# A change to a kernel

A Trainium2 kernel in raw Bass. Each change is traced through the code before it is run; then its result is given, and at the end why.

## The inputs

From the reference program:

~~~python
D_MODEL = 1024
BATCH = 1
SEQ = 512
DEPTH = 2
N_MIXERS = 2
N_A = (DEPTH + N_MIXERS - 1) // N_MIXERS
N_B = DEPTH // N_MIXERS
RWKV_HEAD = 64
RWKV_HEADS = D_MODEL // RWKV_HEAD
D_DECAY_LORA = max(32, int(round(1.8 * D_MODEL ** 0.5 / 32)) * 32)
D_AAA_LORA = max(32, int(round(1.8 * D_MODEL ** 0.5 / 32)) * 32)
D_MV_LORA = max(32, int(round(1.3 * D_MODEL ** 0.5 / 32)) * 32)
D_GATE_LORA = max(32, int(round(0.6 * D_MODEL ** 0.8 / 32)) * 32)
GN_EPS = RWKV_HEAD * 1e-5
ATT_HEADS = 16
ATT_HEAD_DIM = D_MODEL // ATT_HEADS
KV_LATENT = 128
IDX_HEADS = 8
IDX_DIM = 64
TOPK_MAX = 256
TOPK_DIV = 4
Q_BLOCK = 128
DSA_PROJ = ATT_HEADS * ATT_HEAD_DIM + KV_LATENT + IDX_HEADS * IDX_DIM + IDX_DIM + IDX_HEADS
REL_BUCKETS = 32
REL_MAX_DIST = 128
FFN_HIDDEN = -(-8 * D_MODEL // (3 * 256)) * 256
DEEPNORM_ALPHA = (2 * DEPTH) ** 0.25
DEEPNORM_BETA = (8 * DEPTH) ** -0.25
LN_EPS = 1e-5
DEPTH_2 = 1
HEAD_DIM = 64
N_HEADS_NSA = 8
N_KV_NSA = 2
N_HEADS_FOX = 8
def setup_inputs(seed=0):
    out = dict(first_inputs(seed))
    for name, value in second_inputs(seed + 1).items():
        if name != "x":
            out[name + "_2"] = value
    return out
def setup_inputs(seed=0):
    import zlib
    import numpy as np
    out = dict(_drawn_inputs(seed))
    spreads = {}
    factors = {'rwkv_w1': 8.0,
     'rwkv_w2': 8.0,
     'rwkv_a1': 4.354,
     'rwkv_a2': 4.32,
     'rwkv_k_k': 8.0,
     'rwkv_k_a': 6.0,
     'rwkv_lnx_g': 8.0,
     'rwkv_lnx_b': 5.192,
     'dsa_kv_norm': 6.871,
     'q_norm_nsa_2': 4.349,
     'k_norm_cmp_2': 7.334,
     'k_norm_slc_2': 7.906,
     'k_norm_win_2': 7.759,
     'cmp_pos_k_2': 8.0,
     'cmp_pos_v_2': 5.118,
     'q_norm_fox_2': 3.458,
     'k_norm_fox_2': 3.029,
     'ffn2_norm_2': 4.147,
     'ple_gate_norm_2': 26.316,
     'ple_norm_2': 10.834}
    for name, (base, spread) in spreads.items():
        noise = np.random.default_rng([zlib.crc32(name.encode()), seed]).standard_normal(out[name].shape)
        drawn = base * np.exp(spread * noise) if base else spread * noise
        out[name] = jnp.asarray(drawn.astype(out[name].dtype))
    for name, factor in factors.items():
        out[name] = (out[name] * factor).astype(out[name].dtype)
    return out
~~~

## The kernel

This version passes the check below. Parts that the changes do not touch are left out, as marked.

~~~python
import math
from contextlib import ExitStack
import numpy as np
import concourse.bass as bass
from concourse import mybir
P = 128
T = 512
D = 1024
KT = D // P
HID = 2816
HT = HID // P
CH = 64
NCH = T // CH
HD = 64
QT = T // P
SLOTS = (28 * P, 24 * P)
ALPHA = 4.0 ** 0.25
# ... lines 18 to 31 left out
    at, out = 0, {}
    for name, width in parts:
# ... lines 34 to 42 left out
VC = columns(("ada_b", 96), ("ln_g", 32), ("ln_b", 32), ("mu", 48), ("pair", 56), ("ffn1", KT),
# ... lines 44 to 47 left out
    def __init__(self, sem, names, base=0):
        self.sem, self.names, self.next, self.base = sem, list(names), 0, base
        self.index = {n: k + 1 for k, n in enumerate(self.names)}
        assert len(self.index) == len(self.names)
    def enter(self, eng, less=0):
        eng.sem_inc(self.sem, len(self.names) - less)
    def step(self, name):
        assert self.names[self.next % len(self.names)] == name, (self.names[self.next % len(self.names)], name)
        self.next += 1
        return self.sem, 1
    def __call__(self, name, turn=0, before=0):
        return self.sem, self.base + turn * len(self.names) + (len(self.names) * (1 - before) + self.index[name])
class Marks:
    def __init__(self, sem, order):
        self.sem, self.order, self.next = sem, order, 0
        self.index = {name: k + 1 for k, name in enumerate(order)}
        assert len(self.index) == len(order)
    def step(self, name, turn):
        assert self.order[self.next] == (name, turn), (self.order[self.next], name, turn)
        self.next += 1
        return self.sem, 1
# ... lines 69 to 82 stand in the diff
        def sem(name):
            return ctx.enter_context(nc.semaphore(name))
        def keep(name, shape, scope=ctx, dtype=F32):
            return scope.enter_context(nc.sbuf_tensor(name, shape, dtype))
        def steps(name, names):
            return Steps(sem(name), names)
        in_turn = {}
        def steps_again(name, names, turns=1):
# ... lines 91 to 96 stand in the diff
        def alone(eng):
# ... lines 98 to 102 left out
        square, squares_total = keep("tile_squares", [P, 2, T]), keep("squares_total", [P, T])[:, :]
        def twin(name, shape, scope=ctx):
            with ExitStack() as same_place:
                rounded = keep(f"{name}_rounded", shape, same_place, F32R)
            return keep(name, shape, scope), rounded
        slot, slot_rounded = zip(*[twin(f"weights{s}", [P, SLOTS[s]]) for s in range(2)])
        ps = ctx.enter_context(nc.psum_tensor("psum", [P, 8, T], F32))
# ... lines 110 to 119 left out
        SH1, SC1, GT1, SH2, SC2, GT2 = range(6)
# ... lines 121 to 124 left out
            def __init__(self, s, n, who, name):
                self.s, self.base, self.who, self.name = s, planned[s], who, name
                self.before = last_use[s]
                planned[s] += n
                last_use[s] = (who, name, n - 1)
                self.arrival = filled[s], 16
            def slot(self, src):
                return slot[self.s][:, 0:src.shape[-1]]
            def vacated(self, k=None):
                return reached(*self.before) if k is None else self.who(self.name, k, 1)
            def arrived(self, k=0):
                return filled[self.s], k * 16 + 16 * (self.base + 1)
        def wtile(s, k, rows=P, width=P, at=0):
            return slot[s][0:rows, at + k * width:at + (k + 1) * width]
        def row(name, k):
            return d[name][bass.ds(k, 1), :, :].rearrange("a p n -> (a p) n")
        def mm(out, lhsT, rhs, start=True, stop=True):
            return nc.tensor.matmul(out, lhsT, rhs, start=start, stop=stop)
# ... lines 143 to 147 left out
        def phase(**engines):
            for name, program in engines.items():
                programs[name].append(program)
        tables_in = sem("tables_in")
        x_in = [sem(f"x{q}_in") for q in range(4)]
# ... lines 153 to 155 left out
        ADA_FIRST, ADA_TURN = 2 * KT, (12 - 2) * KT // (D // P)
# ... lines 157 to 162 left out
                                                  op1=ALU.add, accum_out=inner[:, j:j + 1])
# ... lines 164 to 171 stand in the diff
            pool_done = steps("mix_pool", [f"own v{j}" for j in range(KT)])
            dve_done = steps("mix_dve", ["kept"] + [n for j in range(KT + 1) for n in [f"{m}{j}" for m in ("inner", "shift", "scale", "kept shift", "kept scale")
# ... lines 174 to 275 left out
            def pe(pe):
                pe_done.enter(pe)
                pe.wait_ge(*act_done("columns"))
                for j in range(KT + 2):
# ... lines 280 to 297 left out
                    for bank, a, b in ((6, 128, 256), (7, 256, 288)):
# ... lines 299 to 320 stand in the diff
                pairs[n] = x[:, q, :].rearrange("p (c n) -> p c n", n=CH)
# ... lines 322 to 325 left out
            cump, kka, yg, ysum = fl["cump"], fl["kka"], fl["yg"], fl["ysum"]
            y, ysq, yn = (by_chunk(flat[n]) for n in ("y", "ysq", "yn"))
            gates, bonuses = (fl["g"], x[:, 2, :]), (fl["bv"], x[:, 3, :])
# ... lines 329 to 351 left out
            DV = (["A0e", "A0", "A1", "X0", "bonus", "Y1", "Nab", "Nrb", "-y var", "ada0", "Y2", "-y rstd", "-yn", "ada1", "+cum", "+cump", "+ka",
                   "Y3", "+kk0", "ada2", "ada3", "Nak", "Nrk", "Y4", "ada4", "ada5", "+nrm max", "+nrm rec", "Y5", "ada6", "ada7",
                   "+kk", "+kka", "+key", "M0", "S0", "R0", "S1", "+rkr", "M1", "S2", "R1", "ada8", "S3", "ada9", "ada bias", "S4", "S5", "S6"])
            PO = ["XT0", "A2", "A3", "A4", "-y bonus", "-y out", "A5", "+a", "+b", "+r", "+k"]
            pe_did = Marks(sem("rec_pe"), order(["k", "w", "a", "r", "nsum", "v", "nrm", "g", "bonus sum"], PE))
# ... lines 357 to 362 stand in the diff
            last_use[1] = (dve_did, f"ada{ADA_TURN - 1}", N - 1)
            def cell(banks, c, n=CH, of=NCH):
                at = c % of // 2 * n
# ... lines 366 to 383 left out
            def sp(sp):
# ... lines 385 to 394 left out
                for i in range(N):
                    for j in range(ADA_TURN):
# ... lines 397 to 405 left out
                            values(i + 1)
# ... lines 407 to 412 stand in the diff
                pool.wait_ge(once_in, 16)
                pool.wait_ge(tables_in, 32)
                tt = nc.gpsimd.tensor_tensor
                def inputs(p):
# ... lines 417 to 422 left out
                    tt(pairs["b"][:, :, :], by_chunk(flat["kka"]), by_chunk(flat["Winv"]), ALU.mult).then_inc(*pool_did.step("b", p))
                    pool.wait_ge(*act_did("r", p))
                    tt(sides[p % 2][:, :, CH:2 * CH], by_chunk(flat["r"]), by_chunk(flat["Wt"]), ALU.mult).then_inc(*pool_did.step("r", p))
                    pool.wait_ge(*dve_did("key", p))
# ... lines 427 to 432 stand in the diff
                def outputs(i):
# ... lines 434 to 440 stand in the diff
                    pool.wait_ge(*pool_did("XT0", i))
# ... lines 442 to 460 stand in the diff
                copy = nc.scalar.activation
                def decay_and_rate(p):
                    act.wait_ge(*pe_did("w", p))
                    copy(fl["sig"], ps[:, 4, :], ACT.Sigmoid, bias=pv(p, W0)).then_inc(*act_did.step("sig", p))
# ... lines 465 to 488 left out
                def v_input(p):
                    act.wait_ge(*pe_did("v", p))
                    if p:
                        act.wait_ge(*dve_did("bonus", p - 1))
# ... lines 493 to 498 stand in the diff
                def deviation(i):
                    act.wait_ge(*dve_did("y var", i))
                    copy(st[:, STD, :], st[:, SUM, :], ACT.Sqrt, bias=const("gn_eps"), scale=1.0 / HD).then_inc(*act_did.step("y std", i))
# ... lines 502 to 507 stand in the diff
                    if i:
                        centered(i - 1)
                    act.wait_ge(*pe_did("v tok", i))
                    copy(grid(v_tok[:, :, :]), cells((0, 1)), ACT.Copy).then_inc(*act_did.step("v tok", i))
# ... lines 512 to 542 left out
                    copy(grid(pairs["k_tok"]), cells((6, 7)), ACT.Copy).then_inc(*act_did.step("k tok", i))
# ... lines 544 to 561 stand in the diff
                dve.wait_ge(tables_in, 32)
# ... lines 563 to 581 left out
                    nc.vector.tensor_tensor_scan(fl["cum"], cmask("reset"), fl["sig"], 0.0, ALU.mult, ALU.add).then_inc(*dve_did.step("cum", p))
# ... lines 583 to 702 left out
                for i in range(N):
# ... lines 704 to 709 stand in the diff
                dve.wait_ge(modulated, 4)
# ... lines 711 to 721 stand in the diff
                    mm(ps[:, 4, :], wtile(0, 16, HD), lora["w"][0:HD, :]).then_inc(*pe_did.step("w", p))
                    mm(ps[:, 5, :], wtile(0, 17)[HD:P, :], lora["a"][HD:P, :]).then_inc(*pe_did.step("a", p))
                def norm_sums(p):
                    pe.wait_ge(*act_did("kk sq", p))
# ... lines 726 to 738 left out
                    mm(ps[:, 3, :], wtile(0, 26), lora["g0"][:, :], True, False)
                    mm(ps[:, 3, :], wtile(0, 27), lora["g1"][:, :], False, True).then_inc(*pe_did.step("g", p))
# ... lines 741 to 744 left out
                def feature_major(i):
                    pe.wait_ge(*dve_did("yn", i))
                    for c in range(NCH):
                        last = each_head(bank(5)[:, c, :], yn[:, c, :], eye)
                    last.then_inc(*pe_did.step("y fm", i))
# ... lines 750 to 916 left out
# ... lines 917 to 925 stand in the diff
                self.mean, self.source, self.gain, self.later, self.roots = mean, source, gain, later, roots
                self.dve = (steps_again if source is None and later is None else steps)(
# ... lines 928 to 1032 left out
        class TwoRoots:
# ... lines 1034 to 1125 left out
            def update(self, dve, did, j, half, product):
# ... lines 1127 to 1138 left out
                dve.wait_ge(*did(f"second{j}"))
                nc.vector.tensor_tensor(x[:, j, :], x[:, j, :], self.scaled[1], ALU.add).then_inc(*did.step(f"sum{j}"))
            def add(self, pool, did):
# ... lines 1142 to 1199 stand in the diff
            full = keep(f"{name}_in", [P, 2, T], scope) if parts and whole is None else None
# ... lines 1201 to 1315 left out
        def rms_norm(name, scope, source, ready, gains, out, between=None, units=None, bank=5, later=None, whole=None, beside=None):
# ... lines 1317 to 1391 left out
        class Split:
            def __init__(self, name, scope, tiles=HT // 2):
                self.hi = [keep(f"{name}_hi{u}", [P, tiles * P], scope, F32R) for u in range(2)]
                self.lo = [keep(f"{name}_lo{u}", [P, tiles * P], scope, F32R) for u in range(2)]
        def split_hi(sp_, s, u, width):
            return nc.scalar.activation(sp_.hi[u][:, 0:width], slot[s][:, u * width:(u + 1) * width], ACT.Copy)
        def split_lo(sp_, s, u, width, eng=nc.vector):
            return eng.tensor_tensor(sp_.lo[u][:, 0:width], slot[s][:, u * width:(u + 1) * width],
                                           sp_.hi[u][:, 0:width].bitcast(F32), ALU.subtract)
        def three_passes(out, sp_, u, k, source, first, final):
            hi, lo = sp_.hi[u][:, k * P:(k + 1) * P], sp_.lo[u][:, k * P:(k + 1) * P]
            mm(out, hi, source[0], first, False)
            mm(out, hi, source[1], False, False)
            return mm(out, lo, source[0], False, final)
# ... lines 1406 to 1412 stand in the diff
                    part(eng, u)
            def first_hi(self, act, u):
                if u == 0:
                    act.wait_ge(*self.loads[0].arrived(0))
                split_hi(self.split, 0, u, self.width).then_inc(*self.hi_split.step())
            def first_lo(self, eng, u):
                eng.wait_ge(*self.hi_split.unit(0, 0, u))
                split_lo(self.split, 0, u, self.width, eng).then_inc(*self.lo_split.step())
        def silu_tiles(name, scope):
            return [keep(f"{name}_{n}", [P, 2, T], scope) for n in ("silu", "full")]
        def gated(halves, own, source, hid, ready, following, later=None):
# ... lines 1424 to 1575 left out
        def split_project(halves, stream, source, ready, factor, x_ready, units_free=None, into=None, gain=None, later=None, following=None, roots=None):
# ... lines 1577 to 1656 left out
            phase(sp=sp, pe=pe, act=act, dve=dve)
# ... lines 1658 to 1663 stand in the diff
            name = halves.name
            hid = parts_of(f"{name}_hidden", scope, HT)
            own = own or silu_tiles(name, scope)
            down = Halves(f"{name}_down", halves.split, HT, KT // 2)
            done = gated(halves, own, source, hid, ready, down, later)
            return split_project(down, f"{name}_out", [(hid[0][:, k, :], hid[1][:, k, :]) for k in range(HT)], done, factor, x_ready, into=into,
                                 gain=gain, later=later)
        def split_project_alone(name, split, source, ready, units_free, factor, x_ready=()):
# ... lines 1672 to 1677 left out
        def paired_attention(name, scope, units, out, ready, made=None, masks_made=None, over=(), small=None, ending=None, probs=None):
# ... lines 1679 to 1796 left out
            def dve(dve):
                if made is not None:
                    made.dve(dve, 0, TR)
                for t in range(-1, N + 5):
# ... lines 1801 to 1848 left out
                    if parts and t >= 4 and t - 4 < N and last[t - 4]:
                        i = units[t - 4]["pair"]
                        dve.wait_ge(out_hi, p0 + i + 1)
                        nc.vector.tensor_tensor(out[1][:, i, :], ps[:, O + i % 2, :], out[0][:, i, :].bitcast(F32),
                                                ALU.subtract).then_inc(out_lo, 1)
            phase(pe=pe, act=act, dve=dve)
            done = lambda name, turn=0: (out_lo, pairs) if parts else (out_hi, p0 + pairs)
# ... lines 1856 to 1865 stand in the diff
# ... lines 1866 to 2004 left out
                def step(name, bank, k):
                    last = three_of(ps[:, bank, :], weight(name, k), (h[0][:, k, :], h[1][:, k, :]), k == 0, k == KT - 1)
                    if k == KT - 1:
                        last.then_inc(*pe_done.step(name))
# ... lines 2009 to 2191 left out
                def act(act, i, bank):
                    act.wait_ge(KeysAndValues.keys_made, i + 1)
                    nc.scalar.activation(made_keys[:, i % 3, :], ps[:, bank, :], ACT.Copy).then_inc(KeysAndValues.keys_copied, 1)
                @staticmethod
                def dve(dve, i, bank):
                    dve.wait_ge(KeysAndValues.values_made, i + 1)
                    nc.vector.tensor_copy(made_vals[:, i % 3, :], ps[:, bank + 1, :]).then_inc(KeysAndValues.values_copied, 1)
# ... lines 2199 to 2236 left out
                def sp(sp):
                    sp.wait_ge(*self.load.vacated())
                    sp.dma_start(self.load.slot(row("mix_0", 0)), row("mix_0", 0)).then_inc(*self.load.arrival)
# ... lines 2240 to 2252 left out
            def split_hi(self, act, n):
                nc.scalar.activation(self.hi[n][:, 0:D], self.raw(n), ACT.Copy).then_inc(*self.act_did.step(f"hi{n}"))
# ... lines 2255 to 2322 left out
            def pool(pool):
                pool.wait_ge(*reached(*branch[0]))
                nc.gpsimd.memset(kcmp[:, :], 0.0).then_inc(zeroed, 1)
                nc.gpsimd.memset(vcmp[:, :], 0.0).then_inc(zeroed, 1)
                nc.gpsimd.memset(z[:, 4, :], 1.0).then_inc(zeroed, 1)
# ... lines 2328 to 2509 left out
                nc.vector.tensor_tensor_scan(c2[:, 0, :], z[:, 4, :], z[:, 0, :], 0.0, ALU.mult, ALU.add).then_inc(*dve_done.step("cum"))
# ... lines 2511 to 2518 left out
        def head_inputs(scope, h, cc, ready, split, weights, early):
# ... lines 2520 to 2602 left out
            def split_hi(act, name, i):
                if i:
                    act.wait_ge(*pe_done(name, i - 1))
                act.wait_ge(*(n_load if name == "nq" else f_load).arrived(i))
# ... lines 2607 to 2613 stand in the diff
                    act.wait_ge(*pe_done(name, i))
                    nc.scalar.activation(sq[name][:, :], ps[:, bank, :], ACT.Square).then_inc(*act_done.step(f"{name} sq", i))
# ... lines 2616 to 2621 left out
                def value_weights(n):
                    act.wait_ge(*pe_done(("nq", "fq")[n], N - 1))
                    act.wait_ge(*v_loads[n].arrived())
                    for m in range(2):
                        at = slot[1 - n][:, m * D:(m + 1) * D]
                        last = nc.scalar.activation(parts[("nq", "fq")[n]][m], at, ACT.Copy)
# ... lines 2628 to 2633 stand in the diff
                    square("nq", NQ, i)
# ... lines 2635 to 2782 left out
        def gated_embedding(scope, source, split, sums, made, free):
# ... lines 2784 to 2869 left out
            def dve(dve):
# ... lines 2871 to 2885 left out
                for j in range(KT):
# ... lines 2887 to 2903 left out
# ... lines 2904 to 2916 stand in the diff
            with ExitStack() as scope:
                branch, x_ready = layer_norm("ln00", scope, 0, 0, summed, (0, SH2, SC2, source), units)
            with ExitStack() as scope:
                summed = feed_forward(units, scope, source, branch, (0, GT2), x_ready)
# ... lines 2921 to 3028 left out
    own, by = s % CH, np.arange(CH)[None, :]
# ... lines 3030 to 3041 left out
    half = HD // 8
# ... lines 3043 to 3045 left out
    for part in range(2):
# ... lines 3047 to 3067 left out
def kernel(**inputs):
# ... lines 3069 to 3071 left out
    def tiles(w):
        k, m = w.shape
        return w.reshape(k // P, P, m // P, P).transpose(2, 1, 0, 3).reshape(m // P, P, (k // P) * P)
# ... lines 3075 to 3080 left out
    def feature_major(v):
        return np.ascontiguousarray(v.reshape(T, -1, P).transpose(2, 1, 0))
# ... lines 3083 to 3105 left out
    second = [tiles(pad(w, P)) for w in (a["rwkv_w2"][0], np.concatenate([np.zeros_like(a["rwkv_a2"][0]), a["rwkv_a2"][0]]),
                                         a["rwkv_g2"][0][:P], a["rwkv_g2"][0][P:])]
    r, k, v = (tiles(a["rwkv_w_rkv"][0, m]) for m in range(3))
    d["rwkv"] = np.concatenate([k, r] + second[:2] + [v] + second[2:], 2)
    d["rwkv_out"] = tiles(a["rwkv_w_out"][0])
# ... lines 3111 to 3129 left out
    qa, kc, vc, ks, vs, kw, vw, ga, qf, kf, vf, fl = np.split(a["w_in_2"][0], np.cumsum(sizes)[:-1], 1)
# ... lines 3131 to 3146 left out
    nc = bacc.Bacc("TRN2", target_bir_lowering=False, num_devices=1)
# ... lines 3148 to 3153 stand in the diff
    build(nc, t)
    got = run_bass_kernel_spmd(nc, [d], core_ids=[0]).results[0]["out_features"]
    return np.ascontiguousarray(got.transpose(2, 1, 0)).reshape(1, T, D)
~~~

## The check

Each version is built for the chip and then run in the instruction-level simulator with its race detector on. The run must end, and the outputs must be finite and agree with the reference within bounds. A version can fail by a data race, a semaphore race, a deadlock, NaN or inf, wrong values, a read of memory that it has not written, or a refusal by the build. The simulator fills memory that was never written with NaN and refuses most reads of bytes that still belong to an earlier tile. The race detector takes semaphore waits and drains, with what follows from them, as order. Queue order serves between TensorE's matmuls and transposes, except in the row-tile case below; on another engine it does not order a compute instruction's write after an earlier compute instruction's read, whatever the distance. It also counts as data races, when nothing orders them, two engines on one PSUM bank and 32-partition quadrant, reads included; two matmuls from different row tiles of one tiling mode into one bank and quadrant; and two Pool instructions in which different Q7 cores both read or both write the same 16 partitions, the cores being counted from each operand's start partition. A wait on an engine's compute instruction covers its earlier compute instructions. Most reads of SBUF or PSUM bytes last written under another tensor's name are refused, padding included.

## Change 1, to the kernel above

~~~diff
--- before.py
+++ after.py
@@ -69,14 +69,14 @@
     def __call__(self, name, turn=0, before=0):
         return self.sem, self.index[name, turn - before]
 class Units:
-    def __init__(self, sem):
-        self.sem = sem
+    def __init__(self, sem, base=0):
+        self.sem, self.base = sem, base
     def step(self):
         return self.sem, 1
     def unit(self, turn, s, u):
-        return self.sem, turn * 4 + (2 * s + u + 1)
+        return self.sem, self.base + turn * 4 + (2 * s + u + 1)
     def __call__(self, s, turn, before=0):
-        return self.sem, turn * 4 + (2 * s + 2 - 4 * before)
+        return self.sem, self.base + turn * 4 + (2 * s + 2 - 4 * before)
 def build(nc, d):
     ctx = ExitStack()
     with ctx:
@@ -91,6 +91,10 @@
             s, base = in_turn.get(name) or (sem(name), 0)
             in_turn[name] = s, base + (turns + 1) * len(names)
             return Steps(s, names, base)
+        def units_again(name, turns):
+            s, base = in_turn.get(name) or (sem(name), 0)
+            in_turn[name] = s, base + 4 * turns
+            return Units(s, base)
         waited = sem("waited")
         def reached(who, name, turn=0):
             return who(name, turn)
@@ -164,8 +168,12 @@
         MIX = ["r", "k", "v", "w", "a", "g"]
         def time_mix_inputs(scope, hin):
             h = hin[:, :, 1:T + 1]
-            xs = {m: keep(f"mixed_{m}", [P, KT, T], scope) for m in "rkv"}
-            lora = {m: keep(f"lora_{m}", [P, T], scope) for m in ("w", "a", "g0", "g1")}
+            xs, mixed_lo = {}, {}
+            for m in "rk":
+                xs[m], mixed_lo[m] = twin(f"mixed_{m}", [P, KT, T], scope)
+            xs["v"] = keep("mixed_v", [P, KT, T], scope)
+            lora = {m: keep(f"lora_{m}", [P, T], scope) for m in ("wa", "g0", "g1")}
+            lora["w"] = lora["a"] = lora["wa"]
             pe_done = steps("mix_pe", [n for j in range(KT + 2) for n in [f"scale{j}"] * (j < KT) + [f"lora{j - 2}"] * (j >= 2)])
             act_done = steps("mix_act", ["columns", "rows"] + [f"{m}{j}" for j in range(KT) for m in ("hin", "own w", "own a", "own g", "own k")]
                              + [f"own r{j}" for j in range(KT)] + ["w", "a", "g0", "g1"])
@@ -299,22 +307,30 @@
                         last = mm(ps[0:b - a, bank, :], w[:, a:b], tmp[:, 2, f % 2, :], f == 0, f == KT - 1)
                     last.then_inc(*pe_done.step(f"lora{f}"))
             phase(sp=sp, act=act, pe=pe, dve=dve, pool=pool)
-            return xs, lora, pe_done, act_done, dve_done
-        def recurrence(scope, h, xs, lora, mix_pe, mix_act, mix_dve):
+            return xs, mixed_lo, lora, pe_done, act_done, dve_done
+        def three_of(out, left, right, first, final):
+            mm(out, left[0], right[0], first, False)
+            mm(out, left[1], right[0], False, False)
+            return mm(out, left[0], right[1], False, final)
+        def recurrence(scope, h_rounded, xs, mixed_lo, lora, mix_pe, mix_act, mix_dve, tail):
             before_X = keep("before_X", [P, NCH, 2 * CH], scope)
             after_X = keep("after_X", [P, NCH, 2 * CH], scope)
-            join = [keep(f"join{n}", [P, NCH, CH], scope) for n in range(2)]
+            join = [after_X[:, 4 * n:4 * n + 4, :].rearrange("p c (a n) -> p (c a) n", n=CH) for n in range(2)]
             v_tok = keep("v_tok", [P, NCH, CH], scope)
             St = keep("state", [P, 2, CH], scope)
             pairs = {n: keep(n + "_pairs", [P, NCH, CH], scope) for n in ("Nab", "Nak", "XT", "b", "k", "Y")}
             sides = [keep(f"ar_pairs{n}", [P, NCH, 2 * CH], scope) for n in range(2)]
             cr = keep("const_recurrence", [P, CR["all"][1]], scope)
             N = D // P
-            yout = h
+            mixed_hi = {"k": keep("mixed_k_hi", [P, KT, T], scope, F32R)[:, :, :], "r": h_rounded[:, :, 0:T]}
+            heads_hi = {m: keep(f"{m}_weights_hi", [P, D], scope, F32R) for m in "kr"}
+            HEADS_AT = {"k": 0, "r": KT, "v": 18}
             W0, A0, KK, KA, RK, LG, LB = range(7)
             flat = {n: keep(n, [P, T], scope) for n in
-                    ("r", "v", "g", "sig", "a", "kk0", "sq", "kka", "kk", "k", "rkr", "bv", "cum", "cump", "Wt", "Winv", "Wprev",
-                     "y", "ysq", "yn", "yg", "ysum")}
+                    ("r", "v", "g", "sig", "a", "kk0", "k", "rkr", "bv", "cum", "Wt", "Winv", "Wprev")}
+            flat["y"], flat["yg"], flat["sq"] = square[:, 0, :], square[:, 1, :], squares_total
+            for n, m in (("cump", "sig"), ("kk", "kk0"), ("kka", "a"), ("yn", "y"), ("ysq", "yg"), ("ysum", "yg")):
+                flat[n] = flat[m]
             both = x[:, 0:2, :].rearrange("p a (c n) -> p (a c) n", n=2 * CH)
             pairs["b_tok"], pairs["Nrb"] = both[:, :, 0:CH], both[:, :, CH:2 * CH]
             for q, n in ((4, "k_tok"), (5, "R"), (6, "Nrk"), (7, "X")):
@@ -357,6 +373,9 @@
             act_did = Marks(sem("rec_act"), order(["sig", "a", "k", "kk sq", "Winv", "Wprev", "Wt", "r", "kk norm", "v"], AC))
             dve_did = Marks(sem("rec_dve"), order(["cum", "cump", "ka", "kk0", "nrm max", "nrm rec", "kk", "kka", "key", "rkr"], DV))
             pool_did = Marks(sem("rec_pool"), order(["a", "b", "r", "k"], PO))
+            tiles_hi, tiles_lo = (steps(f"mixed_{n}", [f"{m}{j}" for m in "kr" for j in range(KT)]) for n in ("hi", "lo"))
+            weights_hi, weights_lo = (steps(f"pair_{n}", ["k", "r"]) for n in ("hi", "lo"))
+            y_sent, y_back = sem("pair_sent"), [sem(f"pairs_back{n}") for n in range(2)]
             loads = Loads(0, N, pe_did, "g")
             heads_in, heads_width = sem("rwkv_heads_in"), 18 * P
             ada_in = [sem(f"ada_pair{n}_in") for n in range(2)]
@@ -407,6 +426,17 @@
                         if j == 7 and i < N - 2:
                             sp.wait_ge(*pe_did("r", i + 1))
                             heads(i + 2)
+                        if j == 1 and i == N - 1:
+                            sp.wait_ge(*pe_did("g", N - 1))
+                            sp.wait_ge(y_sent, 16 * (N - 2))
+                            sp.dma_start(tail["raw"][:, 0:N - 2, :], d["pair_scratch"][0:N - 2, :, :].rearrange("i p t -> p i t")).then_inc(
+                                y_back[0], 16)
+                        if j == 7 and i:
+                            sp.wait_ge(*pool_did("y out", i - 1))
+                            sp.dma_start(d["pair_scratch"][i - 1, :, :], yg).then_inc(y_sent, 16)
+                        if j == 7 and i == N - 1:
+                            sp.wait_ge(y_sent, 16 * (N - 1))
+                            sp.dma_start(tail["raw"][:, N - 2, :], d["pair_scratch"][N - 2, :, :]).then_inc(y_back[1], 16)
             def pool(pool):
                 pool.wait_ge(*mix_dve(f"v{KT - 1}"))
                 pool.wait_ge(*mix_pe(f"lora{KT - 1}"))
@@ -427,6 +457,16 @@
                     if p:
                         pool.wait_ge(*pe_did("k tok", p - 1))
                     tt(pairs["k"][:, :, :], by_chunk(flat["k"]), by_chunk(flat["Winv"]), ALU.mult).then_inc(*pool_did.step("k", p))
+                def mixed_low(m, tiles):
+                    for j in tiles:
+                        pool.wait_ge(*tiles_hi(f"{m}{j}"))
+                        pool.wait_ge(*pe_did(m, 0))
+                        tt(mixed_lo[m][:, j, :], xs[m][:, j, :], mixed_hi[m][:, j, :].bitcast(F32), ALU.subtract).then_inc(*tiles_lo.step(f"{m}{j}"))
+                def heads_low(p):
+                    for m in "kr":
+                        w = slice(HEADS_AT[m] * P, HEADS_AT[m] * P + D)
+                        pool.wait_ge(*weights_hi(m, p - 1))
+                        tt(slot_rounded[0][:, w], slot[0][:, w], heads_hi[m][:, :].bitcast(F32), ALU.subtract).then_inc(*weights_lo.step(m))
                 def part(i, k):
                     tt(grid(join[k % 2][:, :, :]), grid(pairs["Nab"][:, :, :]), spread(cmask(f"level{k}")), ALU.mult).then_inc(
                         *pool_did.step(f"A{k}", i))
@@ -434,7 +474,7 @@
                     pool.wait_ge(*act_did("y gn", i))
                     tt(ysum, yg, bonuses[i % 2], ALU.add).then_inc(*pool_did.step("y bonus", i))
                     pool.wait_ge(*pool_did("y bonus", i))
-                    tt(yout[:, i, :], ysum, gates[i % 2], ALU.mult).then_inc(*pool_did.step("y out", i))
+                    tt(yg, ysum, gates[i % 2], ALU.mult).then_inc(*pool_did.step("y out", i))
                 def turn(i):
                     pool.wait_ge(*dve_did("A0", i))
                     tt(grid(pairs["XT"][:, :, :]), grid(join[0][:, :, :]), spread(cmask("eye")), ALU.add).then_inc(*pool_did.step("XT0", i))
@@ -442,19 +482,32 @@
                     pool.wait_ge(*pe_did("X0", i))
                     pool.wait_ge(*dve_did("Nab", i))
                     part(i, 2)
+                    if i == 0:
+                        mixed_low("r", range(0, 3))
                     pool.wait_ge(*pe_did("Y1", i))
                     part(i, 3)
+                    if i == 0:
+                        mixed_low("r", range(3, 5))
                     pool.wait_ge(*pe_did("Y2", i))
                     part(i, 4)
                     if i:
                         outputs(i - 1)
                     pool.wait_ge(*pe_did("Y3", i))
+                    if i == 0:
+                        mixed_low("r", range(5, KT))
                     part(i, 5)
                     if i < N - 1:
                         inputs(i + 1)
+                    if i < N - 2:
+                        heads_low(i + 2)
+                tiles_lo.enter(pool)
+                weights_lo.enter(pool)
+                mixed_low("k", range(KT))
                 inputs(0)
+                heads_low(1)
                 for i in range(N):
                     turn(i)
+                tail["pool"](pool)
                 outputs(N - 1)
             def act(act):
                 act.wait_ge(tables_in, 32)
@@ -493,6 +546,8 @@
                     copy(fl["v"], ps[:, 2, :], ACT.Copy).then_inc(*act_did.step("v", p))
                 def centered(i):
                     act.wait_ge(*pe_did("y", i))
+                    if i:
+                        act.wait_ge(y_sent, 16 * i)
                     copy(grid(y), cells((0, 1)), ACT.Copy).then_inc(*act_did.step("y", i))
                     act.wait_ge(*act_did("y", i))
                     copy(ysq, y, ACT.Square).then_inc(*act_did.step("y sq", i))
@@ -502,6 +557,15 @@
                 def group_norm(i):
                     act.wait_ge(*pe_did("y fm", i))
                     copy(yg, ps[:, 5, :], ACT.Identity, bias=pv(i, LB), scale=pv(i, LG)).then_inc(*act_did.step("y gn", i))
+                def mixed_high(m):
+                    for j in range(KT):
+                        act.wait_ge(*mix_dve(f"{m}{j}"))
+                        copy(mixed_hi[m][:, j, :], xs[m][:, j, :], ACT.Copy).then_inc(*tiles_hi.step(f"{m}{j}"))
+                def heads_high(p):
+                    act.wait_ge(heads_in, (p + 1) * 16)
+                    for m in "kr":
+                        w = slice(HEADS_AT[m] * P, HEADS_AT[m] * P + D)
+                        copy(heads_hi[m][:, :], slot[0][:, w], ACT.Copy).then_inc(*weights_hi.step(m))
                 def turn(i, more):
                     act.wait_ge(*pe_did("g", i))
                     copy(gates[i % 2], ps[:, 3, :], ACT.Copy).then_inc(*act_did.step("g", i))
@@ -544,18 +608,28 @@
                     for half, banks in enumerate(((0, 1), (4, 5))):
                         act.wait_ge(*pe_did(f"F{half}", i))
                         copy(grid(after_X[:, 4 * half:4 * half + 4, :]), cells(banks, 4, 2 * CH), ACT.Copy).then_inc(*act_did.step(f"F{half}", i))
+                    if i < N - 2:
+                        heads_high(i + 2)
                     if more:
                         v_input(i + 1)
+                tiles_hi.enter(act)
+                weights_hi.enter(act)
                 decay_and_rate(0)
                 k_input(0)
+                mixed_high("k")
                 decays(0)
                 r_input(0)
                 key_norm(0)
+                act.wait_ge(*mix_dve(f"v{KT - 1}"))
+                mixed_high("r")
                 v_input(0)
+                heads_high(1)
                 for i in range(N):
                     turn(i, i < N - 1)
+                tail["act"](act)
                 centered(N - 1)
                 deviation(N - 1)
+                tail["act second"](act)
                 group_norm(N - 1)
             def dve(dve):
                 dve.wait_ge(once_in, 16)
@@ -704,6 +778,7 @@
                     turn(i, i < N - 1)
                 squares_sum(N - 1)
                 normalized(N - 1)
+                tail["dve"](dve)
                 dve.wait_ge(*dve_did("ada bias", N - 1))
                 for a, b in ((2, 3), (4, 6), (7, 9), (10, 12)):
                     ts(mods[:, a * KT:b * KT], mods[:, a * KT:b * KT], 1.0, None, ALU.add).then_inc(modulated, 1)
@@ -711,11 +786,19 @@
             def pe(pe):
                 eye = cmask("eye")
                 def projection(p, m, b, tiles):
-                    at = {"k": 0, "r": KT, "v": 18}[m]
+                    at = HEADS_AT[m]
                     for k in tiles:
                         if p == 0:
                             pe.wait_ge(*mix_dve(f"{m}{k}"))
-                        last = mm(ps[:, b, :], wtile(0, at + k), xs[m][:, k, :], k == 0, k == KT - 1)
+                        if p == 0 or m == "v":
+                            last = mm(ps[:, b, :], wtile(0, at + k), xs[m][:, k, :], k == 0, k == KT - 1)
+                            continue
+                        if k == 0:
+                            pe.wait_ge(*weights_lo(m, p - 1))
+                        if p == 1:
+                            pe.wait_ge(*tiles_lo(f"{m}{k}"))
+                        w, lo = heads_hi[m][:, k * P:(k + 1) * P], slot_rounded[0][:, (at + k) * P:(at + k + 1) * P]
+                        last = three_of(ps[:, b, :], (w, lo), (mixed_hi[m][:, k, :], mixed_lo[m][:, k, :]), k == 0, k == KT - 1)
                     if k == KT - 1:
                         last.then_inc(*pe_did.step(m, p))
                 def decay_and_rate(p):
@@ -917,9 +1000,9 @@
                 pe.wait_ge(once_in, 16)
                 for i in range(N):
                     turn(i, i < N - 1)
-                feature_major(N - 1)
+                tail["feature major"] = lambda: feature_major(N - 1)
             phase(sp=sp, act=act, pe=pe, dve=dve, pool=pool)
-            return yout, pool_did, "y out", N - 1
+            return yg, (pool_did, "y out", N - 1), (pe_did, "y", N - 1), (act_did, "y", N - 1), y_back
         tiles_total = slot[0][:, HT * P + 2 * P:HT * P + 2 * P + T]
         class Sums:
             def __init__(self, name, mean, source=None, gain=None, later=None, roots=None):
@@ -1142,58 +1225,6 @@
                 for j in range(KT):
                     pool.wait_ge(*did(f"first{j}"))
                     nc.gpsimd.tensor_tensor(x[:, j, :], x[:, j, :], self.scaled[0], ALU.add).then_inc(*self.pool_did.step(f"add{j}"))
-        def project(name, stream, sources, ready, factor, x_ready=()):
-            n = KT // 2
-            pe_done = steps(f"{name}_pe", ["product0", "product1"])
-            sums = Sums(name, not isinstance(factor, float))
-            loads = [Loads(s, n, pe_done, f"product{s}") for s in range(2)]
-            def sp(sp):
-                for s in range(2):
-                    sp.wait_ge(*loads[s].vacated())
-                with sp.Fori(0, n) as i:
-                    for s in range(2):
-                        sp.wait_ge(*loads[s].vacated(i))
-                        sp.dma_start(loads[s].slot(row(stream, i * 2 + s)), row(stream, i * 2 + s)).then_inc(*loads[s].arrival)
-            def pe(pe):
-                pe_done.enter(pe)
-                for r in ready:
-                    pe.wait_ge(*reached(*r))
-                for j in range(KT):
-                    i, s = j // 2, j % 2
-                    pe.wait_ge(*loads[s].arrived(i))
-                    if j >= 2:
-                        pe.wait_ge(*sums.dve(f"sum{j - 2}"))
-                    for k, src in enumerate(sources):
-                        if j == KT - 1 and k == len(sources) - 2:
-                            sums.first_tiles(pe)
-                        last = mm(ps[:, s, :], wtile(s, k), src, k == 0, k == len(sources) - 1)
-                    last.then_inc(*pe_done.step(f"product{s}"))
-            def act(act):
-                sums.act.enter(act)
-                for j in range(KT - 1):
-                    sums.square(act, j)
-            def dve(dve):
-                sums.dve.enter(dve)
-                for r in x_ready:
-                    dve.wait_ge(*reached(*r))
-                for j in range(KT):
-                    if j == KT - 1:
-                        sums.add_square(dve, j - 1)
-                    sums.update(dve, j, pe_done(f"product{j % 2}", j // 2), factor)
-                    sums.add(dve, j)
-            phase(sp=sp, pe=pe, act=act, dve=dve)
-            return sums
-        def residual_again(ready):
-            act_done = steps("again_act", ["scaled"])
-            def act(act):
-                act_done.enter(act)
-                for r in ready:
-                    act.wait_ge(*reached(*r))
-                act.dma_start(x[:, :, :], d["x"][:, :, :]).then_inc(x_in[0], 16)
-                act.wait_ge(x_in[0], 32)
-                nc.scalar.activation(x[:, :, :], x[:, :, :], ACT.Copy, scale=ALPHA).then_inc(*act_done.step("scaled"))
-            phase(act=act)
-            return act_done, "scaled"
         def layer_norm(name, scope, layer, half_layer, sums, following, units=None, whole=None):
             parts = following and isinstance(following[3], tuple)
             gain, into, rooted = (following[1], following[4], following[5]) if following and following[0] == "gain" else (None, None, None)
@@ -1406,7 +1437,7 @@
         class Halves:
             def __init__(self, name, split, tiles, turns):
                 self.name, self.split, self.width = name, split, tiles // 2 * P
-                self.hi_split, self.lo_split = Units(sem(f"{name}_hi_split")), Units(sem(f"{name}_lo_split"))
+                self.hi_split, self.lo_split = units_again("weights_hi_split", turns), Units(sem(f"{name}_lo_split"))
                 self.loads = [Loads(s, turns, self.lo_split, s) for s in range(2)]
             def first(self, eng, part):
                 for u in range(2):
@@ -1658,6 +1689,126 @@
             if roots:
                 phase(pool=lambda pool: roots.add(pool, sums.dve))
             return sums
+        def recurrence_out(scope, tail, done, factor):
+            last, y_out, y_read, y_copied, y_back = done
+            split = Split("rwkv_out_weights", scope, KT // 2)
+            halves = Halves("rwkv_out", split, KT, KT // 2)
+            loads, hi_split, lo_split = halves.loads, halves.hi_split, halves.lo_split
+            parts = parts_of("recurred", scope)
+            tail["raw"] = raw = keep("recurred_again", [P, KT - 1, T], scope)
+            n, half, width = KT // 2, KT // 2, KT // 2 * P
+            pe_done = Marks(sem("rwkv_out_pe"), [("half0", 0), ("half1", 0), ("product0", 0), ("product1", 0)] + [
+                (f"{part}{s}", i) for i in range(1, n) for s in range(2) for part in ("half", "product")])
+            hi_done, lo_done = steps("recurred_hi", [f"hi{k}" for k in range(KT)]), steps("recurred_lo", [f"lo{k}" for k in range(KT - 1)])
+            last_lo = sem("recurred_last_lo")
+            scaled = steps("again_pool", [f"scaled{q}" for q in (0, 2, 3, 1)])
+            sums = Sums("rwkv_out", True)
+            def act_tail(act):
+                hi_done.enter(act)
+                for k in range(KT - 1):
+                    act.wait_ge(y_back[k // (KT - 2)], 16)
+                    nc.scalar.activation(parts[0][:, k, :], raw[:, k, :], ACT.Copy).then_inc(*hi_done.step(f"hi{k}"))
+                for u in range(2):
+                    halves.first_hi(act, u)
+            def pool_tail(pool):
+                lo_done.enter(pool)
+                for k in range(KT - 1):
+                    pool.wait_ge(*hi_done(f"hi{k}"))
+                    nc.gpsimd.tensor_tensor(parts[1][:, k, :], raw[:, k, :], parts[0][:, k, :].bitcast(F32), ALU.subtract).then_inc(
+                        *lo_done.step(f"lo{k}"))
+                for u in range(2):
+                    halves.first_lo(pool, u)
+            def next_hi(act, j, u):
+                i, s = j // 2, j % 2
+                if u == 0:
+                    act.wait_ge(*loads[1 - s].arrived(i + s))
+                act.wait_ge(*pe_done(("half", "product")[u] + str(s), i))
+                split_hi(split, 1 - s, u, width).then_inc(*hi_split.step())
+            def next_lo(dve, j, u):
+                i, s = j // 2, j % 2
+                dve.wait_ge(*hi_split.unit(i + s, 1 - s, u))
+                split_lo(split, 1 - s, u, width).then_inc(*lo_split.step())
+            tail["act"], tail["pool"] = act_tail, pool_tail
+            tail["act second"] = lambda act: next_hi(act, 0, 0)
+            tail["dve"] = lambda dve: next_lo(dve, 0, 0)
+            def sp(sp):
+                for s in range(2):
+                    sp.wait_ge(*loads[s].vacated())
+                    sp.dma_start(loads[s].slot(row("rwkv_out", s)), row("rwkv_out", s)).then_inc(*loads[s].arrival)
+                sp.wait_ge(*reached(*y_read))
+                for q in (0, 2, 3, 1):
+                    if q == 1:
+                        sp.wait_ge(*reached(*y_out))
+                    sp.dma_start(x[:, 2 * q:2 * q + 2, :], d["x"][:, 2 * q:2 * q + 2, :]).then_inc(x_in[q], 16)
+                with sp.Fori(1, n) as i:
+                    for s in range(2):
+                        sp.wait_ge(*loads[s].vacated(i))
+                        sp.dma_start(loads[s].slot(row("rwkv_out", i * 2 + s)), row("rwkv_out", i * 2 + s)).then_inc(*loads[s].arrival)
+            def pool(pool):
+                scaled.enter(pool)
+                for q in (0, 2, 3, 1):
+                    pool.wait_ge(x_in[q], 32)
+                    nc.gpsimd.tensor_scalar(x[:, 2 * q:2 * q + 2, :], x[:, 2 * q:2 * q + 2, :], ALPHA, None, ALU.mult).then_inc(
+                        *scaled.step(f"scaled{q}"))
+            def pe(pe):
+                def tiles(j, u, ks):
+                    for k in ks:
+                        if j == 0:
+                            pe.wait_ge(*lo_done(f"lo{4 * u + k}")) if 4 * u + k < KT - 1 else pe.wait_ge(last_lo, 1)
+                        if j == KT - 1 and u == 1 and k == half - 2:
+                            sums.first_tiles(pe)
+                        last = three_passes(ps[:, j % 2, :], split, u, k, (parts[0][:, 4 * u + k, :], parts[1][:, 4 * u + k, :]),
+                                            k == 0 and u == 0, k == half - 1 and u == 1)
+                    return last
+                def unit(j, u):
+                    pe.wait_ge(*lo_split.unit(j // 2, j % 2, u))
+                pe.wait_ge(*reached(*y_copied))
+                unit(0, 0)
+                tiles(0, 0, range(half)).then_inc(*pe_done.step("half0", 0))
+                unit(0, 1)
+                tiles(0, 1, range(half - 1))
+                tail["feature major"]()
+                unit(1, 0)
+                tiles(1, 0, range(half)).then_inc(*pe_done.step("half1", 0))
+                tiles(0, 1, range(half - 1, half)).then_inc(*pe_done.step("product0", 0))
+                unit(1, 1)
+                tiles(1, 1, range(half)).then_inc(*pe_done.step("product1", 0))
+                for j in range(2, KT):
+                    i, s = j // 2, j % 2
+                    pe.wait_ge(*sums.dve(f"sum{j - 2}"))
+                    unit(j, 0)
+                    tiles(j, 0, range(half)).then_inc(*pe_done.step(f"half{s}", i))
+                    unit(j, 1)
+                    tiles(j, 1, range(half)).then_inc(*pe_done.step(f"product{s}", i))
+            def act(act):
+                sums.act.enter(act)
+                act.wait_ge(*reached(*y_out))
+                nc.scalar.activation(parts[0][:, KT - 1, :], last, ACT.Copy).then_inc(*hi_done.step(f"hi{KT - 1}"))
+                for j in range(KT - 1):
+                    if j:
+                        next_hi(act, j, 0)
+                    next_hi(act, j, 1)
+                    sums.square(act, j)
+            def dve(dve):
+                sums.dve.enter(dve)
+                dve.wait_ge(*hi_done(f"hi{KT - 1}"))
+                nc.vector.tensor_tensor(parts[1][:, KT - 1, :], last, parts[0][:, KT - 1, :].bitcast(F32), ALU.subtract).then_inc(last_lo, 1)
+                for j in range(KT):
+                    i, s = j // 2, j % 2
+                    if j == KT - 1:
+                        sums.add_square(dve, j - 1)
+                    elif j == 0:
+                        next_lo(dve, j, 1)
+                    else:
+                        next_lo(dve, j, 0)
+                    if s == 0:
+                        dve.wait_ge(*scaled(f"scaled{j // 2}"))
+                    sums.update(dve, j, pe_done(f"product{s}", i), factor)
+                    if 0 < j < KT - 1:
+                        next_lo(dve, j, 1)
+                    sums.add(dve, j)
+            phase(sp=sp, pe=pe, act=act, dve=dve, pool=pool)
+            return sums
         def parts_of(name, scope, n=KT):
             return tuple(keep(f"{name}_{p}", [P, n, T], scope, F32R) for p in ("hi", "lo"))
         def feed_forward(halves, scope, source, ready, factor, x_ready=(), own=None, later=None, into=None, gain=None):
@@ -1856,10 +2007,6 @@
             return done, masked
         IH = 8
         TOPK = 128
-        def three_of(out, left, right, first, final):
-            mm(out, left[0], right[0], first, False)
-            mm(out, left[1], right[0], False, False)
-            return mm(out, left[0], right[1], False, final)
         def sparse_attention(scope, full, split, out, normalized):
             h = out
             cs = keep("const_sparse", [P, CS["all"][1]], scope)
@@ -2607,7 +2754,6 @@
                 nc.scalar.activation(parts[name][0], raws[name], ACT.Copy).then_inc(*act_done.step(f"hi {name}", i))
             def early_act(act):
                 split_hi(act, "nq", 0)
-                split_hi(act, "fq", 0)
             early["act"] = early_act
             def act(act):
                 def square(name, bank, i):
@@ -2628,6 +2774,7 @@
                     last.then_inc(*act_done.step("hi v", n))
                 for r in ready:
                     act.wait_ge(*reached(*r))
+                split_hi(act, "fq", 0)
                 act.wait_ge(early["sums_out"], 16)
                 split_hi(act, "fk", 0)
                 for i in range(N):
@@ -2904,13 +3051,13 @@
                     nc.vector.tensor_tensor(x[:, j, :], x[:, j, :], e[:, j, :], ALU.add).then_inc(*dve_done.step(f"sum{j}"))
             phase(sp=sp, pe=pe, act=act, dve=dve)
         with ExitStack() as outer:
-            hin = keep("branch_in", [P, KT, T + 1], outer)
+            hin, hin_rounded = twin("branch_in", [P, KT, T + 1], outer)
+            tail = {}
             with ExitStack() as scope:
-                xs, lora, mix_pe, mix_act, mix_dve = time_mix_inputs(scope, hin)
-                yout, rec_done, name, turn = recurrence(scope, hin[:, :, 1:T + 1], xs, lora, mix_pe, mix_act, mix_dve)
-            recurred = (rec_done, name, turn)
-            scaled = residual_again([recurred])
-            summed = project("rwkv_out", "rwkv_out", [yout[:, k, :] for k in range(KT)], [recurred], (0, GT1), [scaled])
+                xs, mixed_lo, lora, mix_pe, mix_act, mix_dve = time_mix_inputs(scope, hin)
+                done = recurrence(scope, hin_rounded, xs, mixed_lo, lora, mix_pe, mix_act, mix_dve, tail)
+            with ExitStack() as scope:
+                summed = recurrence_out(scope, tail, done, (0, GT1))
         with ExitStack() as outer:
             source = parts_of("ff0_in", outer)
             units = Halves("ff0", Split("ff0_weights", outer), 2 * KT, HT // 2)
@@ -3148,6 +3295,7 @@
     d = {"in_" + k: v for k, v in d.items()}
     t = {k[3:]: nc.dram_tensor(k, v.shape, F32, kind="ExternalInput").ap() for k, v in d.items()}
     t["out"] = nc.dram_tensor("out_features", (P, KT, T), F32, kind="ExternalOutput").ap()
+    t["pair_scratch"] = nc.dram_tensor("pair_scratch", (KT - 1, P, T), F32, kind="Internal").ap()
     scratch = nc.dram_tensor("bias_scratch", (16, BIAS_LEN), F32, kind="Internal")
     t["bias_scratch"] = scratch.ap()
     t["forget_scratch"] = nc.dram_tensor("forget_scratch", (2, 8, T), F32, kind="Internal").ap()
~~~

### Trace

1. The diff, in order.
   - `Units` gains `base`; `units_again` shares one semaphore.
   - `time_mix_inputs`: `mixed_r` and `mixed_k` become twins; `lora["w"]` and `lora["a"]` share a tile.
   - `recurrence`: `join` moves into `after_X`; `y` and `yg` move into `square`; `sq`, `cump`, `kk`, `kka`, `yn`, `ysq`, `ysum` become aliases; `mixed_hi`, `heads_hi` and semaphores are new.
   - SP sends `yg` to `pair_scratch` and reads it into `tail["raw"]`.
   - Pool, Act and PE make and use hi/lo parts of the r and k projections. `tail` hooks enter Act, Pool, DVE and PE.
   - `project` and `residual_again` go; `recurrence_out` replaces them (banks 0, 1; `lo_split`, `hi_split`, `x_in`).
   - `Halves.hi_split` uses the shared semaphore; `three_of` moves; `split_hi(act, "fq", 0)` moves later; `pair_scratch` is declared.

2. `units_again`. `rwkv_out` has `turns` = 4, so it reserves 16 counts. Act makes 2 in `first_hi`, then `next_hi` for j = 0..6 with u = 0, 1 makes 14, 16 in all. The next `Halves` starts at base 16. The count closes.

3. Pair traffic. SP sends pair i-1 at j == 7 of turn i, after `pool_did("y out", i - 1)`. Act's `centered(i)` waits `y_sent` for `16 * i`: 16 at i = 1, 64 at i = 4, 112 at i = 7. Can a later send fill an earlier count? Send i needs `y out` i, which follows `centered(i)`, so only i sends exist then. At i = 7, j == 1 the wait is 96 after six sends, and six pairs come back; pair 6 follows after 112. Each `y_back` semaphore has one DMA. These waits take the full 16 per transfer, as the Trainium skill (DMA: Bandwidth & Descriptors) requires.

4. Where the second scope lands. In KiB: split hi/lo 4 × 2 = 8, `recurred` hi/lo 32, `raw` 14, total 54. The old scope starts with `mixed_r`, `mixed_k`, `mixed_v` at 48 and three lora tiles at 6, also 54. Are these free in turn 7? SP waits `pe_did("g", N - 1)`, which covers the r, v, w, a and g projections, before the DMA into `raw`. Act writes `parts[0]` and `split.hi` only after `y_back`, and Pool follows `hi_done`. The overlay is ordered.

5. The r and k parts. `mixed_low` overwrites `xs[m]` through its twin after `tiles_hi` and `pe_did(m, 0)`, so Act's and PE's earlier reads are done. PE at p = 1 waits `tiles_lo` tile by tile. `heads_high(p)` waits `heads_in` at `(p + 1) * 16`, whose DMA waits for PE's `r` of p-1, so `heads_hi` is free. `heads_low` writes slot 0 after `weights_hi`, and PE waits `weights_lo`. `h_rounded` takes r's hi after `mix_dve` v7. Nothing fails on the printed lines.

6. Aliases. `a` for pair p+1 overwrites `kka`, read by Pool's `b` of p; `sig` overwrites `cump`; `A0` overwrites `after_X`. The deciding waits in Act and DVE are partly left out. These are possible hazards without evidence.

7. x reload. `x[:, 0:2]` and `x[:, 4:8]` come back after `y_read`, and `x[:, 2:4]`, holding gates and bonuses, after `y_out`. Pool scales each quarter after `x_in` at 32, and DVE's `update` waits `scaled{j // 2}` at each even j. Banks 0 and 1 are written after `y_copied`, which is Act's read of `cells((0, 1))`. Bank 5 belongs to `feature_major` until Act reads it. `last` is `square[:, 1, :]`; DVE's `last_lo` precedes product0, which precedes Act's first square. These close.

8. `lo_split` in `recurrence_out`. It is one semaphore, `Units(sem(f"{name}_lo_split"))`, with two incrementing engines. Pool: `for u in range(2): halves.first_lo(pool, u)`, meant as counts 1 and 2. DVE: `next_lo(dve, 0, 0)` in `tail["dve"]`, meant as count 3. PE waits `unit(0, 0)` ≥ 1, `unit(0, 1)` ≥ 2, `unit(1, 0)` ≥ 3. Is Pool's second increment ordered before DVE's first?

9. DVE's chain, backwards.
   - `dve.wait_ge(*hi_split.unit(0, 1, 0))` is count 3 of `hi_split`.
   - Act makes it in `next_hi(act, 0, 0)`, after `loads[1].arrived(0)` and `pe_done("half0", 0)`.
   - PE's half0 follows `unit(0, 0)`, only count 1, and `lo0` to `lo3`.
   - `loads[1]` follows slot 1's last use, DVE's ada9.
   - Act is in front of that at `deviation(N - 1)`, which waits DVE's `y var`; DVE's `normalized(N - 1)` comes after that.

   None of these names Pool's `first_lo` for u = 1. Pool's own u = 1 waits only `hi_split` ≥ 2.

10. Could another Pool event cover it? Pool runs `tail["pool"]` after turn 7 and before `outputs(N - 1)`, so only `y bonus` and `y out` of pair 7, or `scaled`, come after u = 1. `y out` 7 needs `y gn` 7, which needs PE's `y fm`. In PE's program `tail["feature major"]()` comes after `unit(0, 1)` and the first three tiles of the second half, and Act's `group_norm(N - 1)` stands after `tail["act second"]`. So DVE's tail step cannot have waited on any of them; `y fm` itself waits `yn`, before DVE's tail.

11. Consequence. Once count 1 stands and half0 is done, DVE may increment to 2 while Pool is still writing `lo[1]`. PE's wait for 2 in `unit(0, 1)` can be met by Pool's second increment or DVE's first. PE would then read `split.lo[1]` unordered with Pool's write. Pool's subtraction is likely the earlier in time, since DVE's path passes through PE and Act, but the engines synchronise only through semaphores (the Trainium skill, Trainium Architecture — The Big Picture), and nothing here orders the two increments. The count that PE tests is ambiguous.

12. Later `lo_split` counts. DVE's next step, `next_lo(dve, 0, 1)`, is after `hi_done("hi7")`, itself after `y out` 7, so after Pool's u = 1. From there the counts are ordered. `last_lo` and `lo_done` each have one engine. Only the first meeting of the two engines is open.

13. Removed and moved parts. `residual_again` reloaded x through `x_in[0]` alone; all four `x_in` semaphores are now used, each 16 more. `fq`'s hi moves behind Act's `ready` waits, a stricter position. `three_of` is defined in `build` before its users.

14. Weighing. Space, the overlays, pair traffic and x reload are ordered by printed waits. The alias hazards rest on lines left out and rank below. The fault shown by printed lines is the `lo_split` wait for 2, which increments from Pool and DVE can meet. The unordered read of `split.lo[1]` follows from that same wait, so the semaphore race is expected to be met first.

Verdict before the run: it fails with a semaphore race (chance of passing: 24 in 100).

### Result

The version failed with a semaphore race.

~~~text
SemaphoreRace: DVE (I-16809) increments semaphore 150:rwkv_out_lo_split from 2 to 3 and is not ordered after PE (I-5983)'s wait for it >= 2, which can be met by Pool (I-19878) (incremented it to 2) and also by this update: on hardware the wait may pass after either.
~~~

## Trying a fix

Steps 8 to 11 found this fault. The message's count 2 is Pool's second `first_lo`; DVE's 2 to 3 is `next_lo(dve, 0, 0)`; PE's wait for 2 is `unit(0, 1)`. The repair puts DVE's first increment after Pool's second, which one wait in DVE's tail supplies.

~~~diff
--- before.py
+++ after.py
@@ -1731,5 +1731,8 @@
             tail["act"], tail["pool"] = act_tail, pool_tail
             tail["act second"] = lambda act: next_hi(act, 0, 0)
-            tail["dve"] = lambda dve: next_lo(dve, 0, 0)
+            def dve_tail(dve):
+                dve.wait_ge(*lo_split.unit(0, 0, 1))
+                next_lo(dve, 0, 0)
+            tail["dve"] = dve_tail
             def sp(sp):
                 for s in range(2):
~~~

DVE now raises the semaphore only after Pool's increments 1 and 2, so its 3 follows what PE's wait counted. The same edge covers SP's `vacated(1)` for slot 0, also a wait for 2. No count or space changes. Pool's tail needs Act's tail and pairs 0 to 6, none of which needs DVE's tail, so no deadlock is expected. What remains is a later fault hidden so far, such as the shared `weights_hi_split` bases in left-out phases. Chance of passing: 72 in 100.

The patched version passed the check.

The pass confirms that DVE's wait for Pool's second count closes the reported race and that no deadlock follows; the patched version was not run on a chip. This cures the fault. It gives up DVE's freedom to start its first low split while Pool is still on its second. The same wait could stand in Act before `next_hi(act, 0, 0)`. The hidden fault feared for `weights_hi_split` did not appear.

## Why change 1 failed

For a wait for at least a count, an increment that it did not count is safe when it is ordered after the wait, or after the increments that the wait counted. The new wait in DVE supplies the second order. Before the change `project` read its slots directly, so this semaphore did not exist here.

A chip could be harmed by the failing version. The Trainium skill (The Big Picture) says that engines synchronise only through semaphores, so with Pool late PE could read `split.lo[1]` before Pool has written it.

The trace in hindsight. Steps 8 to 11 decided it, and they hold.

Recounted: 2 plus 14 high splits give 16, and in step 4 the second scope's printed tiles and the old scope's first six tiles each total 54 KiB. Step 6 rested on left-out lines and said so; step 5 also leans on the unprinted start of the head loads for p = 1. The patched version keeps the aliases, overlays and pair traffic unchanged, so the check accepts those doubts there; that settles nothing about the chip. Step 11's unordered read is the same fault, and the patched version lacks it. SP's load of slot 0 for i = 1 waits for the same count 2, which the trace did not name.

To carry over. Where a change lets two engines increment one counting semaphore, check for each waited count that every increment it does not count is ordered after that wait, or after the increments that it counts. Order after a wait for a lower count alone is not enough.
